# A change to a kernel

A Trainium2 kernel in raw Bass. Each change is traced through the code before it is run; then its result is given, and at the end why.

## The inputs

From the reference program:

~~~python
D_MODEL = 1024
BATCH = 1
SEQ = 256
DEPTH = 2
HEAD_DIM = 64
ROPE_THETA = 10000.0
A_Q_HEADS = 8
A_KV_HEADS = 2
A_WINDOW = 128
A_BLOCK = 128
B_Q_HEADS = 8
B_Q_RANK = 256
B_IDX_HEADS = 8
B_IDX_DIM = HEAD_DIM
B_TOPK_MAX = 256
B_QBLOCK = 128
C_HEADS = 16
C_BLOCK = 256
C_TOPK = 3
C_QCHUNK = 16
D_FF = 4 * D_MODEL
N_EVEN = (DEPTH + 1) // 2
N_ODD = DEPTH // 2
DN_ALPHA = (2 * DEPTH) ** 0.25
DN_BETA = (8 * DEPTH) ** -0.25
LN_EPS = 1e-5
RMS_EPS = 1e-6
AB_WIDTHS = (A_Q_HEADS * HEAD_DIM, A_KV_HEADS * HEAD_DIM, A_KV_HEADS * HEAD_DIM,
             B_Q_RANK, HEAD_DIM, HEAD_DIM, B_IDX_DIM, B_IDX_HEADS)
AB_IN_WIDTH = sum(AB_WIDTHS)
AB_MIX_WIDTH = (A_Q_HEADS + B_Q_HEADS) * HEAD_DIM
C_WIDTH = C_HEADS * HEAD_DIM
GRID_W = 64
NUM_MIXERS = 2
MIX_WIDTH = D_MODEL
A_HEADS = MIX_WIDTH // HEAD_DIM
A_WIN_ROWS = 8
A_WIN_COLS = 16
B_Q_HEADS_2 = MIX_WIDTH // HEAD_DIM
B_KV_HEADS = 4
B_QBLK = 128
ROPE_SECTION = HEAD_DIM // 2
PLE_DIM = 256
NORM_EPS = 1e-6
def setup_inputs(seed=0):
    out = dict(first_inputs(seed))
    for name, value in second_inputs(seed + 1).items():
        if name != "x":
            out[name + "_2"] = value
    return out
def setup_inputs(seed=0):
    import zlib
    import numpy as np
    out = dict(_drawn_inputs(seed))
    spreads = {}
    factors = {'ab_q_norm': 8.0,
     'ab_sinks': 8.0,
     'norm_g_2': 3.835,
     'a_rpb_2': 6.535,
     'b_q_norm_2': 8.0,
     'b_k_norm_2': 8.0,
     'ple_norm_g_2': 4.694}
    for name, (base, spread) in spreads.items():
        noise = np.random.default_rng([zlib.crc32(name.encode()), seed]).standard_normal(out[name].shape)
        drawn = base * np.exp(spread * noise) if base else spread * noise
        out[name] = __import__('jax').numpy.asarray(drawn.astype(out[name].dtype))
    for name, factor in factors.items():
        out[name] = (out[name] * factor).astype(out[name].dtype)
    return out
~~~

## The kernel

This version passes the check below. Parts that the changes do not touch are left out, as marked.

~~~python
from contextlib import ExitStack
import numpy as np
import concourse.bass as bass
from concourse import mybir
F32 = mybir.dt.float32
F32R = mybir.dt.float32r
BF16 = mybir.dt.bfloat16
I32 = mybir.dt.int32
U32 = mybir.dt.uint32
ALU = mybir.AluOpType
ACT = mybir.ActivationFunctionType
AX = mybir.AxisListType.X
P = 128
S = 256
T = S // P
D = 1024
KD = D // P
HD = 64
# ... lines 19 to 23 left out
SCALE = HD ** -0.5
# ... lines 25 to 27 left out
IW_SCALE = 8 ** -0.5 * HD ** -0.5
# ... lines 29 to 43 left out
TURNED_OUT = ("window", "sparse", "causal")
# ... lines 45 to 54 left out
N_VEC_A = 104
VEC_B = {"ln_g": 0, "ln_b": 32, "norm_g": 64, "ple_g": 80, "q_norm": 96}
N_VEC_B = 98
# ... lines 58 to 84 left out
def make_plan(R):
    plan, tiles = [], []
    count = {"split": 0, "ada": 0, "sums": 0, "product": 0, "job": 0, "rows": 0, "cut": 0, "pair": 0, "index": 0, "gated": 0, "ssq": 0, "high": 0, "x": 0, "half": 0}
# ... lines 88 to 94 left out
    def tick(name, n=1):
        count[name] += n
        return count[name]
    def rows():
        return tick("rows")
    def add(kind, **k):
        plan.append({"kind": kind, **k})
        return plan[-1]
    def banks(pairs=None):
        if pairs is None:
            b = 2 * (pair[0] % 2)
            pair[0] += 1
            pairs = (b, b + 1)
# ... lines 108 to 119 left out
    def job(kind, pairs=None, **k):
        return add(kind, banks=banks(pairs), job=tick("job"), **k)
    def linear(w, c0, width, kc, lhs, end, between=None):
        return linears([(w, c0, width, kc, lhs, end)], between)[0]
    def opened(w, c0, width, kc, lhs, end, pairs=None):
        held, own = [], {}
        step = min(4, kc)
        v = w.rearrange("(k p) n -> p k n", p=P)
        def emit(h, ahead=None, ts=(0, 1), cut=None, spare=False, look=2, ends=True):
            if not held:
                held.extend(banks(pairs))
            if h not in own:
                own[h] = tile(v[:, h * step:(h + 1) * step, c0:c0 + width], step, width, "split", spare, look)
            elif ts == (1,):
                again(own[h])
            last = h == kc // step - 1
            it = add("tokens", tile=own[h], kc=step, width=width, lhs=lhs, off=h * step, banks=held, first=h == 0, last=last,
                     cut=cut or cuts[lhs][h], enter=h == 0, ahead_by=ahead, ts=ts)
            if 0 in ts:
                it["half"] = tick("half")
            if last and ends:
                it["end"] = end
                it["ends"] = ts if ends is True else ends
            return it
        return emit
    def evicted(*items):
        return [(b, used + 1) for it in items for b, used in it["banks"]]
    def linears(ofs, between=None):
# ... lines 148 to 151 left out
        for h in range(2 if ofs[0][3] > 4 else 1):
            for bk, (w, c0, width, kc, lhs, end) in zip(own, ofs):
# ... lines 154 to 157 left out
                it = add("tokens", tile=n, kc=step, width=width, lhs=lhs, off=h * step, banks=bk, ts=(0, 1), ends=(0, 1),
                         first=h == 0, last=last, cut=(cuts if len(ofs) > 1 else known)[lhs][h], enter=h == 0, half=tick("half"))
# ... lines 160 to 168 left out
    def split_rows(src, chunks, dst, wait, affine=None, halves=(0, 1), turned=None, after=None, pairs=None):
        for half in halves:
            a = 4 * half
            n = min(4, chunks - a)
            nb = (n + 1) // 2
            if turned:
                it = turned[half]
                plan.append(it)
                it["kind"] = "turn_split"
            else:
                it = job("turn_split", pairs if chunks <= 4 else (4 + 2 * half, 5 + 2 * half), src=src, a=a, n=n, dst=dst,
                         wait=wait, affine=affine)
            if src == "x" and updated:
                it["updated"] = updated[half]
            it["banks"] = it["banks"][:nb]
            if nb == 1:
                uses[it["banks"][0][0] + 1] -= 1
            it["after"] = after or []
            it["high"] = tick("high")
            place = it["banks"][0][0] % 4
            it["emptied"] = cut_of.get(place, 0)
            tick("cut", nb)
            cut_of[place] = cut_of[(place + 1) % 4] = count["cut"]
            cuts[dst] = (count["cut"] if a == 0 else cuts[dst][0], count["cut"])
    def split_out(half, last):
        if half == 0:
            projected[0] = max(i["tile"] for i in plan if i["kind"] == "tokens" and i["lhs"] == "ht")
        add("split_out", a=4 * half, after=evicted(last), projected=projected[0], high=tick("high"))
        tick("cut", 2)
        cuts["ht"] = (count["cut"] if half == 0 else cuts["ht"][0], count["cut"])
    projected = [0]
    def gate_row(s, pairs=None):
        how, value = ada_end[s, 2]
        it = job("gate_row", pairs, s=s, how=how, after=value)
        summed[2] = it["job"]
        return it
    def turn(cols, slots, after, wait=0, shared=0, bank=7, engine="act"):
        return add("turn", cols=cols, slots=slots, after=after, wait=wait, shared=shared, engine=engine, banks=banks((bank,)), job=tick("job"))
    def turn_all(cols, slot, after, wait, places):
        got = []
        for i, b in enumerate(places):
            got.append(turn(cols[2 * i:2 * i + 2], (slot + 2 * i, slot + 2 * i + 1), after, wait, bank=b))
        return got
    def prepare(n):
        add("prepare", until=count["split"] - 1 + n)
    def attention(spec):
        g0 = count["pair"]
        tick("pair", len(spec) // 2)
# ... lines 217 to 223 stand in the diff
                scale(p - 1)
        def scale(p):
            if "scaled" not in held[p]:
                add("scale", mode=held[p]["mode"], g=g0 + p, scores=held[p]["banks"])
                held[p]["scaled"] = True
        def probs(p):
            if held[p]["mode"] in TURNED_OUT:
                scale(p)
            add("probs", mode=held[p]["mode"], g=g0 + p, p=p, scores=held[p]["banks"], banks=banks((4, 5)))
# ... lines 233 to 239 stand in the diff
    def ada_tiles(n, bank=None):
        first = count["ada"]
        tick("ada", n)
        for i in range(first, first + n):
            (s, part), k = ADA_ORDER[i // 4], i % 4
            w = R["ada_w"][s // 2, s % 2].rearrange("(k p) n -> p k n", p=P)
            view = w[:, 2 * k:2 * k + 2, part * D:(part + 1) * D]
            if (s, part) in BY_MATMUL:
                tile(view, 2, D, "product")
                if k == 0:
                    ada_bank[s, part] = banks((bank,))[0]
                it = add("ada_product", n=tiles[-1]["n"], s=s, part=part, k=2 * k, banks=[ada_bank[s, part]])
                if k == 3:
                    end = add("ada_rows", s=s, part=part, banks=[ada_bank[s, part]], products=it["n"] + 1, after=summed.get(part))
                    ada_end[s, part] = ("rows", evicted(end))
            else:
                tile(view, 2, D, "sums")
                it = add("ada_sum", n=tiles[-1]["n"], s=s, part=part, k=2 * k, after=summed.get(part) if k == 0 and (s, part) not in LATE else None)
                if k == 3:
                    ada_end[s, part] = ("sums", 2 * (it["n"] + 1))
    def columns(s, part, pairs=None):
        how, value = ada_end[s, part]
        bk = banks(pairs)
        for b, _ in bk[1:]:
            uses[b] -= 1
        it = add("columns", s=s, part=part, how=how, after=value, banks=bk[:1], job=tick("job"))
# ... lines 266 to 268 left out
    def mlp(layer, end):
# ... lines 270 to 301 left out
        def up(g, ada=(), copied=None):
            for j in range(2):
# ... lines 304 to 306 left out
                for h in range(2):
# ... lines 308 to 316 left out
                    if copied and h == 0:
                        over = add("turn_hidden", after=copied, banks=banks((0, 1)), buf=0, c0=0, job=tick("job"))
                        ended(over, over["banks"])
            hid_cut[g] = count["cut"]
        def down(g, ada=()):
            for n in range(2):
                if g == 0:
                    yb[n] = banks((4 + 2 * n, 5 + 2 * n))
                for h in range(2):
# ... lines 326 to 330 left out
                    it = add("tokens", tile=t, kc=4, width=512, lhs=("hid", g % 2), off=h * 4, banks=yb[n], ts=(0, 1), ahead_by=3 - h if g == 3 else None,
                             first=g == 0 and h == 0, last=g == 3 and h == 1, cut=hid_cut[g], enter=g == 0 and h == 0, half=tick("half"))
# ... lines 333 to 341 left out
            for t in range(T):
                for h in range(2):
                    if t:
                        again(parted[h][0])
                    it = add("tokens", tile=parted[h][0], kc=4, width=512, lhs=("hid", 1), off=h * 4, banks=yb[1], ts=(t,),
                             first=False, last=h == 1, cut=hid_cut[3], enter=False, ahead_by=2 - h)
# ... lines 348 to 370 left out
    def across(s, t, places, engines):
        for half in range(2):
            it = add("turn_rows", s=s, t=t, a=4 * half, banks=banks((places[half],)), job=tick("job"), wait=rows_of[s - 1, t]["rows"],
# ... lines 374 to 390 left out
    def halves(first, s, extra, ends):
# ... lines 392 to 395 left out
        first(0, 1, ts=(0,), cut=cuts["ht", 0][0])
# ... lines 397 to 399 left out
        first(0, 2, ts=(1,))
# ... lines 401 to 403 left out
        late = first(1, 2, ts=(1,), ends=ends)
# ... lines 405 to 410 left out
    tick("ada", 8)
    def early_product(part, half, k, bank):
        w = R["ada_w"][0, 0].rearrange("(k p) n -> p k n", p=P)
# ... lines 414 to 418 left out
    def early_columns(part, half, bank):
        add("early_columns", part=part, half=half, first=half == part == 0, after=evicted(early_rows[part, half]), banks=banks((bank,)),
            job=tick("job"))
# ... lines 422 to 426 left out
    early_product(1, 0, 4, 3)
    early_columns(1, 0, 1)
    early = [job("turn_early", (4 + 2 * half, 5 + 2 * half), src="x", a=4 * half, n=4, dst="ht", wait=0,
                 affine=("early", half + 1)) for half in range(2)]
    early = [{**it, "turned": True} for it in early]
    split_rows("x", KD, "ht", 0, ("early", 1), turned=early, halves=(0,))
# ... lines 433 to 514 stand in the diff
    split_out(0, o_last)
    prepare(1)
    ada_tiles(1)
    probs(4)
    scores(6, [], left)
    ada_tiles(1)
    values(4, (low, keys)), probs(5)
    scores(7, [], right)
    ada_tiles(1)
    values(5), probs(6)
    y[0](0, 1, ts=(0,))
# ... lines 526 to 528 left out
    y[0](0, 1, ts=(1,))
    o_last = values(7)
    y[1](0, 1, ts=(0,), look=4)
    split_out(1, o_last)
    y[1](0, 2, ts=(1,))
    last_tiles(0)
    mlp(0, None)
# ... lines 536 to 542 stand in the diff
        return count["rows"]
    def turn_pair(p, items, wait):
        turned[p] = turn([P * p, D + P * p], (p, 8 + p), evicted(*items), wait)
    pair[0] = 0
    q0 = halves(q[0], 2, True, (0, 1))
    k[0](0, 2)
    ada_tiles(1)
    k0 = k[0](1, 2)
    ada_tiles(1)
# ... lines 552 to 593 left out
    def out_rows(i, steps, col):
        w = R[("a" if i == 0 else "b") + "_w_out_2"][0]
        y = [opened(w, n * 512, 512, KD, "ht", ("y_rms", n), (2 * n, 2 * n + 1)) for n in range(2)]
        def split(half):
            rows_of_half = first_gated if i == 0 and half == 0 else gated(half, col)
            split_rows("o", KD, "ht", 0, halves=(half,), after=("gated", rows_of_half["n"]))
        steps(y, split)
        for n in range(2):
            it = y[n](1, 2)
            updated[n] = ("bank", evicted(it))
            if n == 0:
                if i == 0:
                    add("axial_tables")
                split_rows(("p", i), 2, "plt", 0, halves=(0,))
            tick("ssq", 2)
        x_rows(VEC_B["ple_g"] + KD * i, 0)
        linear(R["ple_w_proj_2"][i], 0, 512, 2, "plt", ("tok", 0, 0.5, 512))["ahead_by"] = 2
        x_rows(VEC_B["ple_g"] + KD * i, 1)
        linear(R["ple_w_proj_2"][i], 512, 512, 2, "plt", ("tok", 512, 0.5, 512))["ahead_by"] = 2
        norm_rms(2 * i + 1)
        for n in range(2):
            between = (lambda: x_rows(VEC_B["norm_g"] + KD, 0)) if n and i == 0 else None
            it = linear(R["ple_w_gate_2"][i], n * 512, 512, KD, "ht", ("ple", n, 2 * i + 1), between=between)
            it["x"] = tick("x", 2)
            updated[n] = ("x", it["x"])
            tick("ssq", 2)
    w = R["a_w_in_2"][0]
# ... lines 621 to 627 stand in the diff
    tick("ssq", 4)
    norm_rms(0)
    q0 = add("evict", banks=q0["banks"], tile=q0["tile"], half=q0["half"], end=("tok", 0, (0, 0), 512), ends=(0, 1))
    k0 = k[0](1, 2)
    add("bias_table", rows=rows(), part=0)
    bias_rows = count["rows"]
    v[0](0)
# ... lines 635 to 662 left out
    def after_near(y, split):
# ... lines 664 to 670 left out
        y[1](0, 1, ts=(0,))
        split(1)
        y[1](0, 2, ts=(1,))
    out_rows(0, after_near, 3 * D)
    w = R["b_w_in_2"][0]
    def second_half():
        x_rows(VEC_B["norm_g"] + KD, 1)
        norm_rms(2)
    pair[0] = 0
    kv, q0 = linears([(w, c0, 512, KD, "ht", ("tok", c0, (2, 0), 512)) for c0 in (1024, 0)], second_half)
    kv["k_squares"] = 256
    q0["squares"] = 0
    add("k_norm")
    q1 = opened(w, 512, 512, KD, "ht", ("tok", 512, (2, 0), 512), (0, 1))
    q1(0, 2)
# ... lines 686 to 692 stand in the diff
    q1["squares"] = 1
    add("q_scale", half=0)
    def turn_two(p):
        first = p < 4
        turned[p] = turned[p + 1] = turn([P * p, P * (p + 1)], (p, p + 1), evicted(q0 if first else q1), q0_rows if first else q1_rows,
                                         shared=1 if first else 2)
    g[0](0)
    key_turned = [turn([2560 + P * (j + i) for i in range(2)], (8 + j, 9 + j), evicted(kv), key_rows, bank=6 + j // 2) for j in (0, 2)]
    turn_two(0)
    add("q_rope", what=[(512, 8, None, HD)], half=1, rows=rows(), after=evicted(q1))
    q1_rows = count["rows"]
    g[0](1)
    scores(0, key_turned + [turned[0]])
# ... lines 706 to 730 left out
    for it, after in zip(ordered, ordered[1:]):
        if "tile" in it and it["kind"] != "evict":
            late = after["kind"] in ("turn_split", "ln", "index", "turn_rows")
# ... lines 734 to 740 left out
    for t in tiles:
# ... lines 742 to 746 left out
        until = min(max(given[1], t["n"] + t["look"] + 1), len(split))
# ... lines 748 to 768 left out
def block_kernel(nc, R, out, toeplitz):
    plan, order, split, sum_tiles, product_tiles = make_plan(R)
    p_after = [2 * (max(i["g"] for i in plan if i["kind"] == "probs" and i["mode"] == mode) + 1) for mode in ("near", "full")]
    with ExitStack() as ctx:
        def sb(name, shape, dt=F32):
            return ctx.enter_context(nc.sbuf_tensor(name, shape, dt))
        def sem(name):
            return ctx.enter_context(nc.semaphore(name))
# ... lines 777 to 780 left out
        plt_hi = sb("plt_hi", [P, 2, S], F32R)
        plt_lo = sb("plt_lo", [P, 2, S], F32R)
        tok = sb("tok", [P, T, 4 * D])
# ... lines 784 to 787 left out
        full = sb("full", [P, 4, 512])
        probs = sb("probs", [P, 2, 2, T, S])
        probs_t = sb("probs_t", [P, 2, 4, P])
        biased = sb("biased", [P, 2, T, S])
# ... lines 792 to 794 left out
        vec = sb("vec", [P, N_VEC_A + N_VEC_B + T])
# ... lines 796 to 800 left out
        sinr = sb("sinr", [P, T, HD])
        gain = sb("gain", [P, 2, HD])
        stats = sb("stats", [P, T, 2, 6])
        meanvar = sb("meanvar", [P, T, 2])
        ssq = sb("ssq", [P, T, 2])
        rms = sb("rms", [P, 4, 2, T])
# ... lines 807 to 812 stand in the diff
        rs = sb("rs", [P, PAIRS_HELD, T, 2])
        sink_exp = sb("sink_exp", [P, PAIRS_HELD, T, 2])
        iw = sb("iw", [P, T, 8])
        top8 = sb("top8", [P, 8])
        maskb = sb("maskb", [P, 3, P], BF16)
        smask = sb("smask", [P, T, S], BF16)
        def over(owner, offset, name, shape, dt=F32):
            return nc.alloc_sbuf_tensor_at(name, shape, dt, offset=nc.lookup_mloc(owner).addr + offset)
        w_spare = over(probs, 0, "w_spare", [P, TILE], F32R)
        w_lo = over(raw, 0, "w_lo", [P, RAW_SLOTS, TILE], F32R)
        hid_hi = over(tok, 0, "hid_hi", [P, 2, KD, S], F32R)
        hid_lo = over(tok, 2 * KD * S * 4, "hid_lo", [P, 2, KD, S], F32R)
        g_row = over(near_bias, 0, "g_row", [P, D])
        b_row = over(near_bias, 4 * D, "b_row", [P, D])
# ... lines 827 to 833 stand in the diff
        early_consts = over(qkt, 8 * D, "early_consts", [P, N_CONST - N_KEPT])
        ax = over(near_bias, 8 * D, "ax", [P, 2, 2, T, HD])
        angle = over(biased, 0, "angle", [P, 3, T, HD])
        junk = over(biased, 0, "junk", [P, 512])
        g_final = over(near_bias, 0, "g_final", [P, D])
        q_square = over(near_bias, 12 * D, "q_square", [P, 2, T, 512])
        k_square = over(near_bias, 20 * D, "k_square", [P, T, 256])
        q_sum = over(smask, 0, "q_sum", [P, T, 8])
        q_norm = over(smask, 2 * T * 8 * 4, "q_norm", [P, T, 16])
        p_rows = over(probs, 0, "p_rows", [P, T, S])
        pool_a = over(biased, 0, "pool_a", [P, 512])
        pool_b = over(biased, 2 * D, "pool_b", [P, 512])
        assert nc.lookup_mloc(near_bias).dims[1] >= 24 * D
        bank = [ctx.enter_context(nc.psum_tensor(f"bank{b}", [P, 512], F32)) for b in range(8)]
# ... lines 848 to 862 left out
        low_done = sem("low_done")
# ... lines 864 to 876 left out
        rows_ready = sem("rows_ready")
        silu_ready = sem("silu_ready")
        early_affine = sem("early_affine")
        affine_ready = sem("affine_ready")
        resid_done = sem("resid_done")
        first_rows = sem("first_rows")
# ... lines 883 to 888 stand in the diff
        scores_ready = sem("scores_ready")
        negmax_ready = sem("negmax_ready")
        band_ready = sem("band_ready")
        probs_ready = sem("probs_ready")
        probs_turned = sem("probs_turned")
        head_out = sem("head_out")
# ... lines 895 to 957 left out
        def _(sp):
            def vectors():
                sp.dma_start(vec[:, :], R["vectors"]).then_inc(vec_in, 16)
                sp.dma_start(consts[:, :], R["consts"][:, 0:N_KEPT]).then_inc(const_in, 16)
            def early():
                sp.dma_start(early_consts[:, :], R["consts"][:, N_KEPT:N_CONST]).then_inc(early_in, 16)
            for r, t in enumerate(order):
# ... lines 965 to 967 left out
                if r == 4:
                    sp.dma_start(x[:, :, :], R["x"][0].rearrange("(t p) d -> p t d", p=P)).then_inc(x_in, 16)
# ... lines 970 to 979 left out
            for t in range(T):
                sp.wait_ge(rows_ready, plan[-1]["rows"] - T + t + 1)
# ... lines 982 to 984 left out
        def _(pool):
            norms = {(i["s"], i["t"]): i for i in plan if i["kind"] == "ln"}
            tables = [i["rows"] for i in plan if i["kind"] == "bias_table"]
            def bias_rows():
                nc.gpsimd.memset(rpb_rows[:, :, :], 0.0).then_inc(pool_step, 1)
                pool.dma_start(rpb_in_rows[:, :, :], R["a_rpb_2"][0, :, 4:11, :]).then_inc(rpb_in, 16)
# ... lines 991 to 998 left out
                for i, part in enumerate((1, 0)):
                    if i:
                        pool.wait_ge(rows_ready, tables[0])
# ... lines 1002 to 1006 left out
            def gate_bias(s):
                pool.dma_start(gate_row[:, :], R["ada_b"][s // 2, s % 2, 2 * D:3 * D].partition_broadcast(P)).then_inc(gate_in, 16)
            pool.wait_ge(product_done, 7)
            pool.dma_start(sinks[:, 0, :], R["ab_sinks"][0].partition_broadcast(P)).then_inc(misc_in, 16)
            pool.dma_start(gain[:, 0, :], R["b_q_norm_2"][0].partition_broadcast(P)).then_inc(misc_in, 16)
            pool.dma_start(gain[:, 1, :], R["b_k_norm_2"][0].partition_broadcast(P)).then_inc(misc_in, 16)
            for s in range(N_SUB):
# ... lines 1014 to 1020 left out
                pool.dma_start(g_row[:, :], R["ln_g"][s // 2, s % 2].partition_broadcast(P)).then_inc(row_in, 16)
                pool.dma_start(b_row[:, :], R["ln_b"][s // 2, s % 2].partition_broadcast(P)).then_inc(row_in, 16)
# ... lines 1023 to 1025 left out
                if s < 3:
                    pool.wait_ge(rows_ready, norms[s, 1]["rows"])
# ... lines 1028 to 1030 left out
                for t in range(T):
                    pool.wait_ge(rows_ready, norms[s, t]["rows"])
# ... lines 1033 to 1037 left out
            for i in range(2):
                pool.wait_ge(probs_turned, p_after[i])
                pool.dma_start(p_rows[:, :, :], R["p_2"][i, 0].rearrange("(t p) d -> p t d", p=P)).then_inc(p_in[i], 16)
                if i == 0:
# ... lines 1042 to 1055 left out
                    pool.dma_start(g_final[:, :], R["final_norm_g_2"].partition_broadcast(P)).then_inc(final_in, 16)
        @block.scalar
        def _(act):
            steps = [0]
            def link(ins):
                steps[0] += 1
                ins.then_inc(act_step, 1)
                act.wait_ge(act_step, steps[0])
# ... lines 1064 to 1068 left out
            def high_part(n):
                t = split[n]
                act.wait_ge(raw_in[t["slot"]], t["full"])
                if t["prior"] is not None:
                    act.wait_ge(tile_done, t["prior"] + 1)
# ... lines 1074 to 1076 left out
            def squares(t, n):
                nc.scalar.activation(junk[:, :], x[:, t, n * 512:(n + 1) * 512], ACT.Square,
                                     accum_out=ssq[:, t, n:n + 1]).then_inc(ssq_ready, 1)
# ... lines 1080 to 1083 left out
            nc.scalar.activation(cs[:, 1, :], vec[:, VEC_A["c"]:VEC_A["c"] + KD], ACT.Tanh, scale=0.5).then_inc(tanh_ready, 1)
# ... lines 1085 to 1087 left out
            for it in plan:
# ... lines 1089 to 1093 left out
                elif kind == "low_rank":
                    for b, used in it["after"]:
                        act.wait_ge(bank_free[b], used)
                    for t in range(T):
                        nc.scalar.activation(junk[:, 0:256], tok[:, t, 768:1024], ACT.Square, accum_out=ssq[:, t, 0:1]).then_inc(ssq_ready, 1)
# ... lines 1099 to 1123 left out
                elif kind == "turn_rows" and it["engine"] == "act":
# ... lines 1125 to 1129 left out
                    for c in range(4):
                        k = it["a"] + c
                        ins = nc.scalar.activation(full[:, b % 4, c * P:(c + 1) * P], bank[b][:, c * P:(c + 1) * P], ACT.Identity,
                                                   scale=aff[:, it["s"], 0, k:k + 1], bias=aff[:, it["s"], 1, k:k + 1])
                    ins.then_inc(bank_free[b], 1)
                    act.wait_ge(bank_free[b], used + 1)
                    nc.scalar.activation(ht_hi[:, it["a"]:it["a"] + 4, it["t"] * P:(it["t"] + 1) * P],
                                         full[:, b % 4, :].rearrange("p (c s) -> p c s", c=4), ACT.Copy).then_inc(high_copied, 1)
# ... lines 1138 to 1156 left out
                elif kind in ("tokens", "hidden", "up_tokens", "turn_hidden", "evict"):
# ... lines 1158 to 1160 left out
                    if end is None:
# ... lines 1162 to 1166 left out
                    elif end == "hidden":
# ... lines 1168 to 1173 left out
                            act.wait_ge(job_done, it["job"])
                        if it["emptied"]:
                            act.wait_ge(split_done, it["emptied"])
                        link(nc.scalar.activation(full[:, b, :], bank[b][:, :], ACT.Relu))
                        nc.scalar.activation(full[:, b, :], full[:, b, :], ACT.Square).then_inc(bank_free[b], 1)
                        act.wait_ge(bank_free[b], used + 1)
                        nc.scalar.activation(hid_hi[:, it["buf"], c0:c0 + 2, :],
# ... lines 1181 to 1192 stand in the diff
                            ins.then_inc(bank_free[b], 1)
                            if "k_squares" in it:
                                act.wait_ge(bank_free[b], used + 1)
                                n = it["k_squares"]
                                nc.scalar.activation(k_square[:, t, :], tok[:, t, c0:c0 + n], ACT.Square).then_inc(key_squares, 1)
                            if "squares" in it:
                                act.wait_ge(bank_free[b], used + 1)
                                nc.scalar.activation(q_square[:, it["squares"], t, :], tok[:, t, c0:c0 + width], ACT.Square).then_inc(squares_ready, 1)
# ... lines 1201 to 1204 left out
                    elif end[0] == "ple":
                        act.wait_ge(rms_ready, end[2] + 1)
                        for t, (b, used) in enumerate(it["banks"]):
                            came(act, it, t)
                            nc.scalar.activation(full[:, 2 * end[1] + t, :], bank[b][:, :], ACT.Tanh, scale=rms[:, end[2], 1, t:t + 1])\
# ... lines 1210 to 1228 left out
                elif kind == "scores":
                    mode, g = it["mode"], it["g"]
                    for j in range(2):
# ... lines 1232 to 1242 left out
                        for t in range(T):
                            m = head_cols(mode, t)
                            src = biased[:, j, t, :] if mode == "near" else bank[b][:, t * S:t * S + m]
# ... lines 1246 to 1248 left out
                        ins.then_inc(probs_ready if mode == "near" else bank_free[b], 1)
# ... lines 1250 to 1255 left out
                elif kind == "values" and it["mode"] in TURNED_OUT:
                    b, _ = it["banks"][0]
                    act.wait_ge(head_out, 2 * it["g"] + 2)
                    nc.scalar.activation(out_turned[:, it["heads"][0][4] // 2, :], bank[b][:, 0:S], ACT.Copy).then_inc(bank_free[b], 1)
# ... lines 1260 to 1277 left out
        def _(pe):
            def enter(banks):
                for b, used in banks:
                    if used:
                        pe.wait_ge(bank_free[b], used)
            for it in plan:
                kind = it["kind"]
                if kind == "early_product":
# ... lines 1286 to 1292 left out
                    pe.wait_ge(raw_in[t["slot"]], t["full"])
# ... lines 1294 to 1308 left out
                elif kind == "ada_product":
# ... lines 1310 to 1314 left out
                    pe.wait_ge(raw_in[t["slot"]], t["full"])
# ... lines 1316 to 1338 left out
                elif kind == "gate_row":
# ... lines 1340 to 1342 left out
                    else:
                        enter(it["after"])
# ... lines 1345 to 1352 left out
                elif kind == "turn_early" or kind == "turn_split" and not it.get("turned"):
                    enter(it["banks"])
                    if it["src"] == "x":
                        pe.wait_ge(const_in, 16)
                        pe.wait_ge(x_in, 16)
                    if it["wait"] and it["src"] != "xhat":
                        pe.wait_ge(rows_ready, it["wait"])
                    if "updated" in it:
                        how, value = it["updated"]
                        if how == "x":
# ... lines 1363 to 1368 stand in the diff
                        enter(it["after"])
                    if it["src"][0] == "p":
                        pe.wait_ge(p_in[it["src"][1]], 16)
                    for t in range(T):
                        if it["src"] == "xhat":
                            pe.wait_ge(rows_ready, it["wait"] - T + t + 1)
                        for c in range(it["n"]):
                            b = it["banks"][c // 2][0]
                            o = (c % 2) * S + t * P
                            mm = nc.tensor.transpose(bank[b][:, o:o + P], source(it, t, it["a"] + c), ident)
                    mm.then_inc(job_done, 1)
                elif kind == "turn":
                    enter(it["banks"])
                    enter(it["after"])
                    if it["shared"]:
                        pe.wait_ge(pool_rows, it["shared"])
                    if it["wait"]:
                        pe.wait_ge(rows_ready, it["wait"])
                    b, _ = it["banks"][0]
                    for c, col in enumerate(it["cols"]):
                        for t in range(T):
                            o = c * S + t * P
# ... lines 1391 to 1411 left out
                            nc.tensor.matmul(dst, a_hi[:, c, rows], lo[:, k, :], start=it["first"] and k == 0, stop=False)
# ... lines 1413 to 1416 left out
                elif kind == "turn_rows":
                    enter(it["banks"])
                    pe.wait_ge(rows_ready, it["wait"])
# ... lines 1420 to 1465 left out
                elif kind in ("scores", "index"):
# ... lines 1467 to 1487 left out
                    for mm in done:
                        mm.then_inc(index_scores if mode == "index" else scores_ready, 1)
# ... lines 1490 to 1537 left out
        def _(dve):
            steps = [0]
            def link(ins):
                steps[0] += 1
                ins.then_inc(dve_step, 1)
                dve.wait_ge(dve_step, steps[0])
            def affine(at):
                shift, scale = mod[:, at, 0:KD], mod[:, at, KD:2 * KD]
# ... lines 1546 to 1580 left out
            def rope(it, cos, sin, groups, half, tiles=range(T)):
                for n, (col, nh, dup, step) in enumerate(it["what"]):
                    for t in tiles:
# ... lines 1584 to 1595 left out
                        if n == len(it["what"]) - 1 and t == tiles[-1]:
                            ins.then_inc(rows_ready, 1)
                            dve.wait_ge(rows_ready, it["rows"])
# ... lines 1599 to 1630 left out
            for it in plan:
                kind = it["kind"]
                if kind == "ada_sum":
# ... lines 1634 to 1637 left out
                    dve.wait_ge(raw_in[ta["slot"]], ta["full"])
# ... lines 1639 to 1650 left out
                elif kind == "early_columns":
# ... lines 1652 to 1655 left out
                    nc.vector.tensor_tensor(mod[:, 0, at:at + 4], bank[b][:, 0:4], vec[:, at:at + 4], ALU.add).then_inc(bank_free[b], 1)
# ... lines 1657 to 1661 left out
                elif kind == "columns":
# ... lines 1663 to 1666 left out
                    dst, src = mod[:, it["s"], at:at + KD], bank[b][:, 0:KD]
                    if it["how"] == "rows":
                        dst, bias = (v.rearrange("p (c i) -> p i c", c=2) for v in (dst, bias))
                        src = src.rearrange("p (i c) -> p i c", c=2)
                    nc.vector.tensor_tensor(dst, src, bias, ALU.add).then_inc(bank_free[b], 1)
# ... lines 1672 to 1749 left out
                elif kind in ("tokens", "hidden", "up_tokens", "turn_hidden"):
# ... lines 1751 to 1761 left out
                    elif end == "hidden":
# ... lines 1763 to 1766 left out
                        nc.vector.tensor_tensor(full[:, b, :], full[:, b, :], full[:, b, :], ALU.mult).then_inc(bank_free[b], 1)
# ... lines 1768 to 1805 left out
                elif kind == "ln":
# ... lines 1807 to 1810 left out
                    nc.vector.tensor_scalar(u[:, t, :], u[:, t, :], meanvar[:, t, 0:1], rstd[:, 0:1], ALU.subtract, ALU.mult).then_inc(rows_ready, 1)
                    dve.wait_ge(rows_ready, it["rows"])
# ... lines 1813 to 1818 left out
                elif kind in ("rms", "final"):
                    dve.wait_ge(ssq_ready, it["ssq"])
                    v = small[:, 0, 0:T]
                    link(nc.vector.tensor_tensor(v, ssq[:, :, 0], ssq[:, :, 1], ALU.add))
                    link(nc.vector.tensor_scalar(v, v, 1.0 / D, RMS_EPS, ALU.mult, ALU.add))
                    rsqrt(v, T)
                    if kind == "rms":
                        link(nc.vector.tensor_copy(rms[:, it["i"], 0, :], rstd[:, 0:T]))
                        nc.vector.tensor_scalar(rms[:, it["i"], 1, :], rstd[:, 0:T], 0.5, None, ALU.mult).then_inc(rms_ready, 1)
# ... lines 1828 to 1830 left out
                    for t in range(T):
                        nc.vector.scalar_tensor_tensor(u[:, t, :], x[:, t, :], rstd[:, t:t + 1], g_final[:, :], ALU.mult, ALU.mult)\
                            .then_inc(rows_ready, 1)
                        dve.wait_ge(rows_ready, it["rows"] - T + t + 1)
                elif kind == "low_rank":
                    dve.wait_ge(ssq_ready, it["ssq"])
# ... lines 1837 to 1847 stand in the diff
                elif kind == "k_norm":
                    for t in range(T):
                        dve.wait_ge(key_squares, t + 1)
                        link(nc.vector.tensor_reduce(small[:, 0, 4 * t:4 * t + 4], k_square[:, t, :].rearrange("p (h d) -> p h d", h=4), AX, ALU.add))
                    v = small[:, 0, 0:4 * T]
                    link(nc.vector.tensor_scalar(v, v, 1.0 / HD, RMS_EPS, ALU.mult, ALU.add))
                    rsqrt(v, 4 * T)
                elif kind == "k_rope":
                    projected(it)
                    col, nh = it["what"][0][0:2]
                    w = nh * HD
                    for t in range(T):
                        q = tok[:, t, col:col + w].rearrange("p (h d) -> p h d", h=nh)
                        link(nc.vector.tensor_tensor(q, q, rstd[:, t * nh:(t + 1) * nh].unsqueeze(2).broadcast_to([P, nh, HD]), ALU.mult))
                    rope(it, lambda t: ax[:, 1, 0, t, :], lambda t: ax[:, 1, 1, t, :], 2, HD // 4)
# ... lines 1863 to 1871 left out
                elif kind == "q_scale":
                    rsqrt(small[:, 0, :], T * 8)
                    dst = q_norm[:, :, 8 * it["half"]:8 * it["half"] + 8]
                    link(nc.vector.tensor_scalar(dst, rstd[:, :].rearrange("p (t h) -> p t h", t=T), -1.0, None, ALU.mult))
                elif kind == "axial_tables":
                    link(nc.vector.tensor_scalar(gain[:, 0, :], gain[:, 0, :], -SCALE, None, ALU.mult))
# ... lines 1878 to 1890 left out
                elif kind == "bias_table":
                    part = it["part"]
                    dve.wait_ge(bias_in[part], 32)
                    dst = near_bias[:, 8 * part:8 * part + 8, :].rearrange("p h (r k) -> p (h r) k", k=GRID)
                    nc.vector.tensor_tensor(dst, const("near").unsqueeze(1).broadcast_to([P, 48, GRID]), near_rev[:, :, ::-1], ALU.subtract)\
                        .then_inc(rows_ready, 1)
# ... lines 1897 to 1903 stand in the diff
                        dve.wait_ge(bank_free[b], used + 1)
                        for t in range(T):
                            m = head_cols("index", t)
                            src, w = biased[:, j, t, 0:m], iw[:, t, i:i + 1]
                            if i == 0:
                                ins = nc.vector.tensor_scalar(score[:, t, 0:m], src, w, None, ALU.mult)
                            else:
                                ins = nc.vector.scalar_tensor_tensor(score[:, t, 0:m], src, w, score[:, t, 0:m], ALU.mult, ALU.add)
                        ins.then_inc(index_used, 1)
                        dve.wait_ge(index_used, i + 1)
                    if it["p"] == 3:
                        for t in range(T):
                            own = score[:, t, t * P:(t + 1) * P]
                            link(nc.vector.tensor_tensor(own, own, maskb[:, 2, :], ALU.subtract))
                elif kind == "topk":
                    for r in range(it["first"], it["first"] + 4):
                        t = r // 8
                        sc = score[:, t, 0:P * (t + 1)]
                        link(nc.vector.max(top8[:, :], sc))
                        link(nc.vector.match_replace(sc, top8[:, :], sc, PICKED))
                    if it["first"] == 12:
# ... lines 1925 to 2000 left out
                elif kind == "gated":
                    for t in range(T):
                        o = u[:, t, it["half"] * 512:(it["half"] + 1) * 512]
                        nc.vector.tensor_tensor(o, o, tok[:, t, it["col"]:it["col"] + 512], ALU.mult).then_inc(gate_done, 1)
# ... lines 2005 to 2007 left out
def kernel(**inputs):
# ... lines 2009 to 2014 left out
    arrays, rows = {}, {}
    for name in _INS:
        a = np.ascontiguousarray(inputs[name])
        arrays[f"in_{name}"] = a
        rows[name] = nc.dram_tensor(f"in_{name}", a.shape, mybir.dt.from_np(a.dtype), kind="ExternalInput").ap()
    arrays["in_vectors"] = np.ascontiguousarray(vectors.T)
    rows["vectors"] = nc.dram_tensor("in_vectors", (P, N_VEC_A + N_VEC_B + T), F32, kind="ExternalInput").ap()
    arrays["in_consts"] = constants()
    rows["consts"] = nc.dram_tensor("in_consts", (P, N_CONST), F32, kind="ExternalInput").ap()
# ... lines 2024 to 2028 left out
~~~

## The check

Each version is built for the chip and then run in the instruction-level simulator with its race detector on. The run must end, and the outputs must be finite and agree with the reference within bounds. A version can fail by a data race, a semaphore race, a deadlock, NaN or inf, wrong values, a read of memory that it has not written, or a refusal by the build. The simulator fills memory that was never written with NaN and refuses most reads of bytes that still belong to an earlier tile.

## Change 1, to the kernel above

~~~diff
--- before.py
+++ after.py
@@ -217,7 +217,7 @@
         held = {}
         def scores(p, turned, pairs=(2, 3), late=False):
             mode, two = spec[2 * p][0], [i[1:] for i in spec[2 * p:2 * p + 2]]
-            if p and mode in TURNED_OUT and not late:
+            if p and mode in TURNED_OUT and late is False:
                 scale(p - 1)
             held[p] = add("scores", mode=mode, heads=two, g=g0 + p, p=p, banks=banks(pairs), after=evicted(*turned))
             if late:
@@ -233,7 +233,7 @@
         def values(p, after=()):
             return add("values", mode=held[p]["mode"], heads=held[p]["heads"], g=g0 + p, p=p, banks=banks((6,)), after=evicted(*after),
                        turned=evicted(next(i for i in plan if i["kind"] == "probs" and i["g"] == g0 + p)))
-        return scores, probs, values
+        return scores, probs, values, scale
     def gated(half, col):
         return add("gated", half=half, col=col + half * 512, n=tick("gated", T))
     ada_end, ada_bank = {}, {}
@@ -433,82 +433,86 @@
     add("first_split")
     w = R["ab_w_in"][0]
     low = opened(w, 512, 512, KD, "ht", ("tok", 512, 1.0, 512), (0, 1))
+    keys = opened(w, 1024, 200, KD, "ht", ("tok", 1024, 1.0, 200), (2, 3))
     aq = opened(w, 0, 512, KD, "ht", ("tok", 0, -SCALE, 512), (2, 3))
-    keys = opened(w, 1024, 200, KD, "ht", ("tok", 1024, 1.0, 200), (0, 1))
     add("next_split", until=1)
     early_product(0, 1, 0, 2)
     low(0, 0, ts=(0,))
     early_product(0, 1, 4, 2)
     early_product(1, 1, 0, 3)
     low(0, 1, ts=(1,))
+    add("next_split", until=2)
     early_product(1, 1, 4, 3)
     early_columns(0, 1, 4)
     early_columns(1, 1, 5)
-    aq(0, 0, ts=(0,))
-    aq(0, 0, ts=(1,))
-    add("next_high", until=2)
+    keys(0, 1)
     split_rows("x", KD, "ht", 0, ("early", 2), turned=early, halves=(1,))
     low = low(1, 2)
     add("rope_tables")
-    tick("ssq", T)
-    add("low_rank", rows=rows(), after=evicted(low), ssq=count["ssq"])
-    cq_rows = count["rows"]
     add("rope", what=[(512, 2, 2304, HD)], rows=rows(), after=evicted(low))
     ak_rows = count["rows"]
-    aq = aq(1, 2)
-    split_rows("cq", 2, "plt", cq_rows, ("vec", VEC_B["q_norm"]), halves=(0,), pairs=(4, 5))
-    add("rope", what=[(0, 8, None, HD)], rows=rows(), after=evicted(aq))
-    aq_rows = count["rows"]
-    keys(0, 2)
+    split_rows("cq", 2, "plt", 0, ("vec", VEC_B["q_norm"]), halves=(0,), after=evicted(low), pairs=(4, 5))
     keys = keys(1, 2)
-    biq = opened(R["ab_w_uiq"][0], 0, 512, 2, "plt", ("tok", 1792, 1.0, 512), (2, 3))(0, 1)
-    aq_turned = turn_all([2304, 2432], 4, evicted(low), ak_rows, (6,)) + turn_all([0, 128, 256, 384], 0, evicted(aq), aq_rows, (4, 5))
+    add("rope", what=[(1024, 2, 2560, P)], rows=rows(), after=evicted(keys))
+    key_rows = count["rows"]
+    biq = opened(R["ab_w_uiq"][0], 0, 512, 2, "plt", ("tok", 1792, 1.0, 512), (0, 1))(0, 1)
     add("rope", what=[(1792, 8, None, HD)], rows=rows(), after=evicted(biq))
     biq_rows = count["rows"]
-    bq = opened(R["ab_w_uq"][0], 0, 512, 2, "plt", ("tok", 1280, -SCALE, 512), (2, 3))(0, 0)
-    add("rope", what=[(1024, 2, 2560, P)], rows=rows(), after=evicted(keys))
-    key_rows = count["rows"]
-    scores, probs, values = attention([("window", h // 2, h % 2, 4 + h // 4, 640 + HD * (h // 4), h) for h in range(8)]
-                                      + [("sparse", 8 + h // 2, h % 2, 6, 1088, 8 + h) for h in range(8)])
+    aq_turned = turn_all([2304, 2432], 4, evicted(low), ak_rows, (6,))
+    aq(0, 0)
+    tick("ssq", T)
+    add("low_rank", after=evicted(low), ssq=count["ssq"])
+    add("prepare", until=6)
+    key_turned = turn_all([2560, 2688], 6, evicted(keys), key_rows, (5,))
+    biq_turned = turn_all([1792, 1920, 2048, 2176], 12, evicted(biq), biq_rows, (7, 4))
+    scores, probs, values, scale = attention([("window", h // 2, h % 2, 4 + h // 4, 640 + HD * (h // 4), h) for h in range(8)]
+                                             + [("sparse", 8 + h // 2, h % 2, 6, 1088, 8 + h) for h in range(8)])
     def index(p, pairs):
         add("index", heads=[(12 + p, half, 7, 2 * p + half) for half in range(2)], p=p, banks=banks(pairs),
             after=evicted(*key_turned, *biq_turned))
     left, right = (0, 1), (2, 3)
-    biq_turned = turn_all([1792, 1920, 2048, 2176], 12, evicted(biq), biq_rows, (7, 4))
-    key_turned = turn_all([2560, 2688], 6, evicted(keys), key_rows, (5,))
+    index(0, left)
+    index(1, (4, 5))
+    index(2, left)
+    aq(1, 1, ts=(0,))
+    index(3, (4, 5))
+    aq = aq(1, 1, ts=(1,))
+    bq = opened(R["ab_w_uq"][0], 0, 512, 2, "plt", ("tok", 1280, ("cq", 0), 512), right)(0, 0)
+    add("rope", what=[(0, 8, None, HD)], rows=rows(), after=evicted(aq))
+    aq_rows = count["rows"]
+    ada_tiles(2, 7)
+    add("topk", first=0)
+    aq_turned += turn_all([0, 128, 256, 384], 0, evicted(aq), aq_rows, (4, 5))
     scores(0, aq_turned, left)
-    index(0, right)
+    ada_tiles(1)
+    scores(1, [], right, late=None)
+    ada_tiles(1)
+    add("topk", first=4)
+    scale(0)
+    scores(2, [], left, late=None)
+    probs(0)
     ada_tiles(1, 7)
-    index(1, (4, 5))
-    ada_tiles(1)
-    index(2, right)
-    index(3, (4, 5))
-    ada_tiles(1)
-    scores(1, [], right)
-    probs(0)
-    add("topk", first=0)
-    ada_tiles(1)
-    scores(2, [], left)
+    scale(1)
+    scores(3, [], right, late=None)
     values(0, (low,))
-    probs(1)
-    ada_tiles(1, 7)
-    add("topk", first=4)
-    scores(3, [], right)
-    values(1)
     add("rope", what=[(1280, 8, None, HD)], rows=rows(), after=evicted(bq))
     bq_rows = count["rows"]
+    probs(1)
     ada_tiles(1)
+    scale(2)
+    values(1)
     probs(2)
+    scale(3)
+    add("topk", first=8)
+    bq_turned = turn_all([1280, 1408, 1536, 1664], 8, evicted(bq), bq_rows, left)
     values(2)
-    add("topk", first=8)
     probs(3)
-    bq_turned = turn_all([1280, 1408, 1536, 1664], 8, evicted(bq), bq_rows, left)
+    add("topk", first=12)
     ada_tiles(1)
     o_last = values(3)
-    add("topk", first=12)
     ada_tiles(1)
     y = [opened(R["ab_w_out"][0], n * 512, 512, KD, "ht", ("y_ln", n, 0), (2 * n, 2 * n + 1)) for n in range(2)]
-    scores(4, key_turned + bq_turned, left)
+    scores(4, key_turned + bq_turned, left, late=None)
     scores(5, [], right, late=True)
     ada_tiles(1, 7)
     columns(1, 0, (6,))
@@ -536,7 +540,7 @@
     w = R["c_w_in"][0]
     q, k, v = ([opened(w, c0 + j * 512, 512, KD, "ht", ("tok", c0 + j * 512, scale, 512), None if j == 0 and c0 < 2 * D else (0, 1))
                 for j in range(2)] for c0, scale in ((0, -SCALE), (D, 1.0), (2 * D, 1.0)))
-    scores, probs, values = attention([("causal", h // 2, h % 2, 8 + h // 2, 2048 + HD * h, h) for h in range(16)])
+    scores, probs, values, scale = attention([("causal", h // 2, h % 2, 8 + h // 2, 2048 + HD * h, h) for h in range(16)])
     turned = {}
     def roped(it, c0):
         add("rope", what=[(c0, 8, None, HD)], rows=rows(), after=evicted(it))
@@ -621,7 +625,7 @@
     q, k, v = ([opened(w, c0 + j * 512, 512, KD, "ht", ("tok", c0 + j * 512, (0, 0), 512), None if j == 0 and c0 < 2 * D else (0, 1))
                 for j in range(2)] for c0 in (0, D, 2 * D))
     g = [opened(w, 3 * D + j * 512, 512, KD, "ht", ("silu", 3 * D + j * 512, (0, 1), 512, j), (0, 1)) for j in range(2)]
-    scores, probs, values = attention([("near", h // 2, h % 2, 8 + h // 2, 2048 + HD * h, h) for h in range(16)])
+    scores, probs, values, scale = attention([("near", h // 2, h % 2, 8 + h // 2, 2048 + HD * h, h) for h in range(16)])
     pair[0] = 0
     q0 = halves(q[0], 4, False, False)
     k[0](0, 2)
@@ -686,7 +690,7 @@
     add("k_rope", what=[(1024, 4, 2560, HD)], rows=rows(), after=evicted(kv))
     key_rows = count["rows"]
     g = [opened(w, (3 + j) * 512, 512, KD, "ht", ("silu", (3 + j) * 512, (2, 1), 512, j), (0, 1)) for j in range(2)]
-    scores, probs, values = attention([("full", h // 2, h % 2, 8 + h // 4, 1280 + HD * (h // 4), h) for h in range(16)])
+    scores, probs, values, scale = attention([("full", h // 2, h % 2, 8 + h // 4, 1280 + HD * (h // 4), h) for h in range(16)])
     q1 = q1(1, 2)
     add("q_rope", what=[(0, 8, None, HD)], half=0, rows=rows(), after=evicted(q0))
     q0_rows = count["rows"]
@@ -807,6 +811,7 @@
         small = sb("small", [P, 3, 16])
         bits = sb("bits", [P, 16], U32)
         rstd = sb("rstd", [P, 16])
+        cq_norm = sb("cq_norm", [P, 2, T])
         sinks = sb("sinks", [P, 2, 8])
         nmx = sb("nmx", [P, PAIRS_HELD, T, 2])
         sums = sb("sums", [P, PAIRS_HELD, T, 2])
@@ -827,7 +832,7 @@
         ada_sum = over(near_bias, 12 * D, "ada_sum", [P, 3, D])
         late_sum = over(qkt, 0, "late_sum", [P, 2, D])
         gate_row = over(near_bias, 8 * D, "gate_row", [P, D])
-        score = over(plt_hi, 0, "score", [P, T, S])
+        score = tok[:, :, 2816:2816 + S]
         near_rev = over(qkt, 0, "near_rev", [P, 48, GRID])
         rpb_rows = over(qkt, 12 * D, "rpb_rows", [16, 7, 128])
         rpb_in_rows = over(probs_t, 0, "rpb_in_rows", [16, 7, 31])
@@ -883,6 +888,7 @@
         x_ready = sem("x_ready")
         rms_ready = sem("rms_ready")
         ssq_ready = sem("ssq_ready")
+        cq_normed = sem("cq_normed")
         tanh_ready = sem("tanh_ready")
         angle_ready = sem("angle_ready")
         sin_ready = sem("sin_ready")
@@ -1181,12 +1187,18 @@
                                              full[:, b, :].rearrange("p (c s) -> p c s", c=2), ACT.Copy).then_inc(high_copied, 1)
                     elif end[0] in ("tok", "silu"):
                         c0, scale, width = end[1:4]
-                        if isinstance(scale, tuple):
+                        by_cq = isinstance(scale, tuple) and scale[0] == "cq"
+                        if by_cq:
+                            act.wait_ge(cq_normed, 1)
+                        elif isinstance(scale, tuple):
                             act.wait_ge(rms_ready, scale[0] + 1)
                         for t in it["ends"]:
                             b, used = it["banks"][t]
                             came(act, it, t)
-                            value = rms[:, scale[0], scale[1], t:t + 1] if isinstance(scale, tuple) else scale
+                            if by_cq:
+                                value = cq_norm[:, scale[1], t:t + 1]
+                            else:
+                                value = rms[:, scale[0], scale[1], t:t + 1] if isinstance(scale, tuple) else scale
                             ins = nc.scalar.activation(tok[:, t, c0:c0 + width], bank[b][:, 0:width], ACT.Copy, scale=value)
                             if end[0] == "silu":
                                 ins = nc.scalar.activation(full[:, 2 * end[4] + t, :], bank[b][:, :], ACT.Tanh, scale=value)
@@ -1363,6 +1375,8 @@
                             pe.wait_ge(x_ready, value)
                         else:
                             enter(value)
+                    if it["src"] == "cq":
+                        enter(it["after"])
                     if it["src"] == "o" and it["after"][0] == "gated":
                         pe.wait_ge(gate_done, it["after"][1])
                     elif it["src"] == "o":
@@ -1837,11 +1851,9 @@
                     v = small[:, 0, 0:T]
                     link(nc.vector.tensor_scalar(v, ssq[:, :, 0], 1.0 / 256, RMS_EPS, ALU.mult, ALU.add))
                     rsqrt(v, T)
-                    for t in range(T):
-                        ins = nc.vector.tensor_scalar(tok[:, t, 768:1024], tok[:, t, 768:1024], rstd[:, t:t + 1], None, ALU.mult)
-                        if t == T - 1:
-                            ins.then_inc(rows_ready, 1)
-                            dve.wait_ge(rows_ready, it["rows"])
+                    link(nc.vector.tensor_scalar(cq_norm[:, 0, :], rstd[:, 0:T], -SCALE, None, ALU.mult))
+                    nc.vector.tensor_scalar(cq_norm[:, 1, :], rstd[:, 0:T], IW_SCALE, None, ALU.mult).then_inc(cq_normed, 1)
+                    dve.wait_ge(cq_normed, 1)
                 elif kind == "rope":
                     projected(it)
                     rope(it, lambda t: cosr[:, t, :], lambda t: sinr[:, t, :], 1, HD // 2)
@@ -1897,7 +1909,8 @@
                     dve.wait_ge(rows_ready, it["rows"])
                 elif kind == "index":
                     if it["p"] == 0:
-                        link(nc.vector.tensor_scalar(iw[:, :, :], tok[:, :, 1216:1224], IW_SCALE, None, ALU.mult))
+                        for t in range(T):
+                            link(nc.vector.tensor_scalar(iw[:, t, :], tok[:, t, 1216:1224], cq_norm[:, 1, t:t + 1], None, ALU.mult))
                     for j in range(2):
                         b, used = it["banks"][j]
                         i = it["heads"][j][3]
~~~

### Trace

1. The hunks in order.
   - `attention`: the `late is False` test, and `scale` returned too. Three other callers unpack four names.
   - First-layer plan: `keys` moves to banks (2,3) and runs early. `aq` runs late on (2,3), `biq` goes to (0,1) and `bq` to (2,3). `low_rank` loses its row tick. The `index`, `topk`, `scale` and ada steps are reordered.
   - New buffer `cq_norm` [P,2,T] and new semaphore `cq_normed`.
   - `score` moves from `plt_hi` to `tok[:, :, 2816:3072]`.
   - The ACT eviction takes a per-row scale for `("cq", 0)`. PE waits on `it["after"]` for `cq`.
   - DVE `low_rank` writes only `cq_norm`, and `index` forms `iw` from `cq_norm[:, 1]`.

2. Is the arithmetic the same? Before, cq rows were multiplied by rstd and then transposed with the gain. Now raw cq is transposed with the gain, and row scaling commutes with both projection and rope. `bq` had `-SCALE` and now has `rstd * -SCALE`. `biq` keeps 1.0, and its missing positive rstd returns through `iw = tok * (rstd * IW_SCALE)`. ACT's index eviction into `biased` is not printed. If it is the identity or a relu, a positive factor passes through. Values agree.

3. Who writes cq before its transpose? `low` evicts to tok 512..1023, and `enter(it["after"])` waits `bank_free` for banks 0 and 1 at used+1. The old in-place write of 768:1024 is gone, so the remaining accesses are the PE transpose and the ACT squares, both reads. With `wait` 0 the `rows_ready` wait is skipped, and none is needed. This closes.

4. `rows_ready` counts: `low_rank` loses both `rows()` and its increment. The ropes then tick in plan order ak, keys, biq, aq, bq, and DVE walks the same plan. `ssq` ticks by T=2, and ACT makes two increments in `low_rank`. This closes.

5. `cq_norm` order: index 0 is written through `link`. Index 1 increments `cq_normed`, and DVE waits for 1. ACT waits for `cq_normed` 1 before the bq eviction. `low_rank` precedes `index(0)` in the plan, so `iw` reads finished data, and each `iw` write is linked. The semaphore has one increment in total. A `[P,1]` scale on ACT is legal by the Trainium skill's ScalarE page (per-partition pointer operand). The VectorE scalar `cq_norm[:, 1, t:t+1]` is also [P,1].

6. Does `score` in tok collide? The columns in use are aq 0..511, low 512..1023, keys 1024..1223, bq 1280..1791, biq 1792..2303 and ak copies 2304..2559. The key copies are two of width 128 from 2560, ending at 2815. Score takes 2816..3071, inside 4096. `hid_hi` and `hid_lo` alias it, but the MLP comes after sparse scores that depend on `smask`, which depends on topk. `plt_hi` now stays live until bq, which runs after all four index steps, so the old placement would have been overwritten. The new one is safe.

7. Is part of score unwritten? For t=0 topk reads `score[:, 0, 0:128]`. The index step writes `0:m` with `m = head_cols("index", t)`, whose body is left out, as is the tail of topk. The printed topk bound and the mask at `t*P:(t+1)*P` both fit m=128 and 256. The printed lines read nothing wider.

8. PSUM banks. Pair (2,3): early products, keys h0 and h1, aq h0, aq h1 by t, bq, scores(1). Between `aq(0, 0)` and `aq(1, 1)` come turns on 5, 7, 4 and index on (0,1), (4,5), (0,1), then (4,5) between the two t parts. None touches 2 or 3, so aq's accumulation is not cleared. Pair (0,1): low, biq, index 0, index 2, scores 0. Each new holder calls `banks` after the previous one has been emitted. The bank of `cq` is 4 only, and `uses[5]` is reduced. `evicted(aq)` covers both held banks.

9. aq's eviction is split: `ends` is (0,) and then (1,). The first item has `half`, the second does not. `came` is left out, so its wait for t=1 is not visible. `again(own[h])` is called for ts (1,), as for the other split projections. Nothing printed contradicts it.

10. Split tiles number low0=0, keys0=1, low1=2, keys1=3, biq=4, aq0=5, aq1=6, bq=7. `prepare(1)` after aq0 would give `6 - 1 + 1 = 6`, so `until=6` is the same call and names aq1. `next_split until=2` names low1. Does it block? It comes after low0's second use, so tile 0 can be finished by PE. It also precedes the bank 3 eviction that `keys(0, 1)` needs. It would lock only if tile 2's buffer were tile 1's. The slot lines are left out, and tile 2 likely has another buffer than tile 1.

11. Attention order: scores0, scores1, scale0, scores2, probs0, scale1, scores3, values0, probs1, scale2, values1, probs2, scale3, values2, probs3. Can exp(2) deadlock on `probs[:, 0]`? It needs PE probs(0), which needs scale(0), and scale(0) is before scores2 on DVE. PE scores2 needs only exp(0) to free (0,1). For pair 3, scale1 precedes scores3, and probs1 comes before anything waiting for exp(3). PE values1 is after probs1, while ACT's values0 copy is after exp(3), so no cycle forms. scale3 precedes scores4, whose `late=None` skips only a duplicate. `nmx` and `sums` of pair g are consumed before g+2 is written.

12. Ada tiles: from a multiple of four, 2+1+1, then 1+1+1+1, then `(1, 7)`. Bank 7 is supplied at each k=0. biq's turn on 7 is earlier, and no turn uses 7 in between.

13. `junk` overlaps `biased`. ACT writes it in `low_rank`, before its own index writes, and waits for `ssq_ready` after each of these writes. The printed overlays put no DVE rope scratch there. biq_turned fills slots 12..15 only after a rope that follows `rope_tables`, in DVE order. aq rows, turned on (4,5), follow index 3 and precede probs 0.

14. Weighing: no fault follows from a printed line. The riskiest new access is `score` in tok together with plt kept alive. It closes on `score = tok[:, :, 2816:2816 + S]` lying past the last key copy at 2815. What remains is possible trouble in unprinted slot and `came` code (steps 9 and 10), with an unwritten score column after that. The forecast is a pass.

Verdict before the run: it passes the check (chance of passing: 73 in 100).

### Result

The version passed the check. It also gave the right result on a Trainium2 chip.

## Why change 1 passed

A near version failed with a data race:

~~~text
RaceCondition: Single-core race (core 0)
READ(plt_hi) without proper synchronization with prior op WRITE(score_58) which is DVE instruction #109, but this READ is only synchronized with DVE instructions through #108.
Prior Instruction I-8744 : DVE TensorScalarPtr wait:S[bank_free4]>=6 out=[dt.float32@score_58_set:[[512, 128], [1, 128]]] in=[dt.float32@biased_set:[[1024, 128], [1, 128]], dt.float32@iw_set+6:[[16, 128], [1, 1]], dt.float32@score_58_set:[[512, 128], [1, 128]]] op0=AluOpType.mult reverse0=False op1=AluOpType.add reverse1=False apply_transpose=False is_tensor_scalar_addr=False is_scalar_tensor_tensor=True is_tensor_tensor_scan=False negate_second_output=False 
[cut]
~~~

From that version to this one:

~~~diff
--- before.py
+++ after.py
@@ -833,5 +833,5 @@
         late_sum = over(qkt, 0, "late_sum", [P, 2, D])
         gate_row = over(near_bias, 8 * D, "gate_row", [P, D])
-        score = over(plt_hi, 0, "score", [P, T, S])
+        score = tok[:, :, 2816:2816 + S]
         near_rev = over(qkt, 0, "near_rev", [P, 48, GRID])
         rpb_rows = over(qkt, 12 * D, "rpb_rows", [16, 7, 128])
~~~

The easiest place to break was the lifetime of the query latent in `plt_hi`. The old order ran both projections that read "plt", `biq` and `bq`, before the first `index`. The new order keeps `biq` ahead but emits `bq = opened(R["ab_w_uq"][0], ...)` after `index(3, (4, 5))`. With `score = over(plt_hi, 0, "score", [P, T, S])` the accumulating index scores would cover `plt_hi` exactly: both hold 512 fp32 values per partition. `score = tok[:, :, 2816:2816 + S]` prevents that. The last key copy ends at column 2815, score ends at 3071, and `tok` has 4096 columns.

The near version differs only in that line. Its message names a READ of `plt_hi` synchronized through DVE #108, while #109 writes `score_58`. The write waits `bank_free4>=6` and uses `iw_set+6`, which is head 6: the first half of `index(3, (4, 5))`, row tile 0. The reading instruction is not named; it is likely a `bq` matmul. A wait alone would not have helped, since the latent would already be overwritten; that is read from the code, not run.

The deciding rule comes from the code: an overlay may not be written while a later instruction must still read what its owner holds. The message shows the checker enforcing order across the two names. The rest holds because `cq_norm` has its own buffer and ACT waits on `cq_normed` before evicting `bq`.

The trace in hindsight. The forecast was right. Step 6 decided it and predicted the near version's fault.

Step 13 is false: "The printed overlays put no DVE rope scratch there". `angle = over(biased, 0, "angle", [P, 3, T, HD])` lies on the same bytes as `junk`; its users are left out.

Steps 7, 9, 10 and 11 (the `nmx` and `sums` claim) rested on left-out lines. The run settles those doubts for this version, and the message shows 128 columns for index row tile 0.

To carry over. When a reordering moves a buffer's last reader past the writers of a tensor overlaid on it, check that the overlay has moved too, and that its new columns are free for its whole life.
